# A change to a kernel

A Trainium2 kernel in Tile for eight cores. Each change is traced through the code before it is run; then its result is given, and at the end why.

## The inputs

From the reference program:

~~~python
D_MODEL = 1024
BATCH = 1
SEQ = 512
DEPTH = 2
D_FF = 4 * D_MODEL
EPS = 1e-6
NEG_BIG = -1e30
M_HEADS = 4
M_DIM = D_MODEL // 16
M_WIDTH = M_HEADS * M_DIM
M_CONV = 4
M_CHUNK = 128
A_HEADS = 4
A_DIM = D_MODEL // 16
A_WIDTH = A_HEADS * 2 * A_DIM
ROT_DIM = A_DIM // 4
ROPE_THETA = 500000.0
Q_BLOCK = 128
H_HEADS = 4
H_DK = D_MODEL // 16
H_DV = D_MODEL // 16
H_WIDTH = H_HEADS * H_DV
H_CHUNK = 64
D_MIX = M_WIDTH + A_WIDTH + H_WIDTH
M_COLS = 4 * M_WIDTH + 2 * M_HEADS
A_COLS = 3 * A_WIDTH
H_COLS = 4 * H_WIDTH
D_IN = M_COLS + A_COLS + H_COLS
kernel_name = 'hymba_style_mlstm_diffattn_hgrn2'
_drawn_inputs = setup_float32
def setup_float32(seed: int = 0) -> dict:
    key = jax.random.key(0)
    ks = jax.random.split(key, 20)
    f32 = jnp.float32
    nrm = lambda k, shp, s: jax.random.normal(k, shp, f32) * s
    f_bias = jnp.broadcast_to(jnp.linspace(3.0, 6.0, M_HEADS, dtype=f32), (DEPTH, M_HEADS))
    mlstm_gate_b = jnp.stack([nrm(ks[4], (DEPTH, M_HEADS), 0.1), f_bias + nrm(ks[5], (DEPTH, M_HEADS), 0.1)], axis=1)
    return {
        'x': jax.random.normal(ks[0], (BATCH, SEQ, D_MODEL), f32),
        'norm1_g': 1.0 + nrm(ks[1], (DEPTH, D_MODEL), 0.02),
        'w_in': nrm(ks[2], (DEPTH, D_MODEL, D_IN), D_MODEL ** -0.5),
        'mlstm_conv_w': nrm(ks[3], (DEPTH, M_CONV, 2 * M_WIDTH), M_CONV ** -0.5),
        'mlstm_gate_b': mlstm_gate_b,
        'mlstm_norm_g': 1.0 + nrm(ks[6], (DEPTH, M_DIM), 0.02),
        'diff_q_norm_g': 1.0 + nrm(ks[7], (DEPTH, A_DIM), 0.02),
        'diff_k_norm_g': 1.0 + nrm(ks[8], (DEPTH, A_DIM), 0.02),
        'diff_lambda': nrm(ks[9], (DEPTH, 4, A_DIM), 0.1),
        'diff_subln_g': 1.0 + nrm(ks[10], (DEPTH, 2 * A_DIM), 0.02),
        'hgrn_lb_param': nrm(ks[11], (DEPTH, H_HEADS * H_DK), 1.0),
        'hgrn_norm_g': 1.0 + nrm(ks[12], (DEPTH, H_DV), 0.02),
        'w_out': nrm(ks[13], (DEPTH, D_MIX, D_MODEL), D_MIX ** -0.5),
        'norm2_g': 1.0 + nrm(ks[14], (DEPTH, D_MODEL), 0.02),
        'w_up': nrm(ks[15], (DEPTH, D_MODEL, D_FF), D_MODEL ** -0.5),
        'w_down': nrm(ks[16], (DEPTH, D_FF, D_MODEL), D_FF ** -0.5),
    }
def setup_float32(seed=0):
    import zlib
    import numpy as np
    out = dict(_drawn_inputs(seed))
    spreads = {}
    factors = {'mlstm_norm_g': 8.0,
     'diff_q_norm_g': 4.968,
     'diff_k_norm_g': 4.705,
     'diff_subln_g': 4.471,
     'hgrn_lb_param': 3.101,
     'hgrn_norm_g': 8.0}
    for name, (base, spread) in spreads.items():
        noise = np.random.default_rng([zlib.crc32(name.encode()), seed]).standard_normal(out[name].shape)
        drawn = base * np.exp(spread * noise) if base else spread * noise
        out[name] = __import__('jax').numpy.asarray(drawn.astype(out[name].dtype))
    for name, factor in factors.items():
        out[name] = (out[name] * factor).astype(out[name].dtype)
    return out
def setup_inputs():
    return {k: jnp.asarray(v).astype(jnp.bfloat16) for k, v in setup_float32(0).items()}
~~~

## The kernel

This version passes the check below. Parts that the changes do not touch are left out, as marked.

~~~python
import math
import ml_dtypes
import numpy as np
import concourse.bass as bass
import concourse.tile as tile
from concourse import mybir
AF = mybir.ActivationFunctionType
ALU = mybir.AluOpType
AX = mybir.AxisListType
BF = mybir.dt.bfloat16
F32 = mybir.dt.float32
G8 = [list(range(8))]
T = 512
EPS = 1e-6
DBG = None
LEVELS = [64, 32, 16, 8, 4, 2, 1]
def input_shard_spec():
    c8 = ("core_a", "core_b", "hbm")
    return {
        "w_out": (None, None, c8),
        "w_up": (None, None, c8),
        "w_down": (None, c8, None),
    }
# ... lines 24 to 71 left out
def kernel(tc, ins, outs):
    nc = tc.nc
    C = _consts()
    pid = nc.partition_id()
    h4 = pid % 4
    def dump(name, ap):
        if DBG is not None:
            shp = list(ap.shape)
            d = nc.dram_tensor("dbg_" + name, shp, ap.dtype)
            DBG.append(("dbg_" + name, shp))
            nc.sync.dma_start(out=d[:] if len(shp) == 2 else d[:, :, :], in_=ap)
    with tc.tile_pool(name="sb", bufs=1) as sb, tc.tile_pool(name="wk", bufs=2) as wk, tc.tile_pool(
        name="ps", bufs=8, space=bass.MemoryType.PSUM
    ) as ps, tc.manual_schedule(engines={mybir.EngineType.PE, mybir.EngineType.SP}):
        nc.scalar.preload_act_table_set("natural_log_exp_and_others")
        def pt(name):
            return ps.tile([128, 512], F32, name=name, tag="b")
        def ptb(name):
            return ps.tile([128, 1024], BF, name=name, tag="b")
        V, S, PE, POOL = nc.vector, nc.scalar, nc.tensor, nc.gpsimd
        def warm(n, p):
            for _ in range(n):
                PE.matmul(p[:], cid[:], filler[:], start=True, stop=True)
        x_ap = ins["x"]
        xin = sb.tile([128, 4, 1024], BF, name="xin", tag="part")
        xo = sb.tile([128, 4, 128], BF, name="xo")
        cid = sb.tile([128, 128], BF, name="cid")
        spg = sb.tile([8, 128], BF, name="spg")
        spo = sb.tile([4, 128], BF, name="spo")
# ... lines 101 to 104 left out
        sp = sb.tile([16, 128], BF, name="sp")
        nc.vector.memset(sp[:], 0.0)
        rowp = sb.tile([1, 768], BF, name="rowp")
        nc.gpsimd.memset(rowp[:], 0.0)
        win = [sb.tile([128, 8, 514], BF, name=f"win{l}") for l in range(2)]
        wo = [sb.tile([128, 8, 128], BF, name=f"wo{l}") for l in range(2)]
        wu = [sb.tile([128, 8, 512], BF, name=f"wu{l}") for l in range(2)]
        wd = [sb.tile([128, 4, 1024], BF, name=f"wd{l}") for l in range(2)]
        cA = sb.tile([128, 384], BF, name="cA")
        cB = sb.tile([128, 17 * 128], BF, name="cB")
        cT = cB[:, 0:2048].bitcast(F32)
        trif = sb.tile([128, 128], F32, name="trif")
# ... lines 117 to 120 left out
        def load_win(l):
            w = ins["w_in"][l].rearrange("(k p) c -> p k c", p=128)
            def piece(dst, base, stride, n):
                nc.sync.dma_start(out=win[l][:, :, dst : dst + n], in_=w[:, :, bass.ds(h4 * stride + base, n)])
            return piece
        def load_win_a(l):
            piece = load_win(l)
            for j in (1, 0, 2):
                piece(128 * j, 1032 + 512 * j, 128, 128)
        def load_win_b(l):
            piece = load_win(l)
            for dst, base in (
                (0, 0), (64, 256), (128, 2568), (192, 2824), (256, 768), (320, 3336), (386, 512), (450, 3080),
            ):
                piece(dst, base, 64, 64)
            piece(384, 1024, 1, 1)
            piece(385, 1028, 1, 1)
        def load_rest(l):
            woap = ins["w_out"][l]
            nc.sync.dma_start(out=wo[l][:, 0:4, :], in_=woap[256:768, :].rearrange("(s p) c -> p s c", p=128))
            nc.sync.dma_start(out=wo[l][0:64, 4:8, :], in_=woap[0:256, :].rearrange("(s p) c -> p s c", p=64))
            nc.sync.dma_start(out=wo[l][64:128, 4:8, :], in_=woap[768:1024, :].rearrange("(s p) c -> p s c", p=64))
            nc.sync.dma_start(out=wu[l][:], in_=ins["w_up"][l].rearrange("(k p) c -> p k c", p=128))
            nc.sync.dma_start(out=wd[l][:], in_=ins["w_down"][l].rearrange("(k p) c -> p k c", p=128))
# ... lines 145 to 185 left out
        ones = sb.tile([128, 128], BF, name="ones")
        V.memset(ones[:], 1.0)
        filler = sb.tile([128, 512], BF, name="filler")
        POOL.memset(filler[:], 1.0)
        onesf = sb.tile([128, 128], F32, name="onesf")
        V.memset(onesf[:], 1.0)
        epst = sb.tile([128, 1], F32, name="epst")
        V.memset(epst[:], EPS)
        nrow = sb.tile([1, 512], F32, name="nrow")
        POOL.memset(nrow[:], -1e30)
        scol = sb.tile([128, 1], F32, name="scol")
        V.memset(scol[0:64, :], 1.0)
        V.memset(scol[64:128, :], 0.125)
        zr = sb.tile([128, 4], F32, name="zr")
# ... lines 200 to 202 left out
        gcol = sb.tile([128, 12], F32, name="gcol")
        V.tensor_copy(gcol[:, 0:8], p[:, 0:8])
        identf = sb.tile([128, 128], F32, name="identf")
        V.tensor_copy(identf[:], cid[:])
        sst = sb.tile([128, 4], F32, name="sst0")
        def first_stats():
            for b in range(4):
                xsq = wk.tile([128, 1024], BF, name="xsq", tag="xsq", bufs=1)
                S.activation(xsq[:], xin[:, b, :], AF.Square, accum_out=sst[:, b : b + 1])
        def x_tiles(nm):
            return [sb.tile([128, 8, 260], BF, name=f"x{nm}h{h}", tag=f"xall{h}", bufs=2) for h in range(2)]
        def xtok(xa, k, b):
            return xa[b // 2][:, k, 128 * (b % 2) : 128 * (b % 2) + 128]
        xall = x_tiles("0")
        xres = sb.tile([128, 512], F32, name="xres0")
        def first_res():
            p = ptb("xot")
            for b in range(4):
                PE.transpose(p[:, b * 128 : (b + 1) * 128], xo[:, b, :], cid[:])
            PE.transpose(p[:, 512:516], spo[:], cid[0:4, 0:4])
            V.tensor_copy(xres[:], p[:, 0:512])
            V.tensor_copy(gcol[:, 8:12], p[:, 512:516])
        def first_x(xlo=None):
            for k in range(8):
                p = ptb(f"xt{k}")
                g = gcol[:, k : k + 1]
                for b in range(4):
                    PE.transpose(p[:, b * 128 : (b + 1) * 128], xin[:, b, k * 128 : (k + 1) * 128], cid[:])
                for h in range(2):
                    ph = p[:, 256 * h : 256 * h + 256]
                    xh = xall[h][:, k, 0:256]
                    if xlo is not None or k % 4 == 3:
                        S.activation(xh, ph, AF.Copy, scale=g)
                    else:
                        V.tensor_scalar(xh, ph, g, None, op0=ALU.mult)
                    if xlo is not None:
                        V.scalar_tensor_tensor(xlo[h][:, k, :], ph, g, xh, op0=ALU.mult, op1=ALU.subtract)
        pc = sb.tile([128, 16], F32, name="pc")
        rb = sb.tile([128, 768], F32, name="rb")
        nlam = sb.tile([128, 2], F32, name="nlam")
        def small_cols():
            p = ptb("spt")
            PE.transpose(p[:, 0:16], sp[:], cid[0:16, 0:16])
            V.tensor_copy(pc[:], p[:, 0:16])
        def small_rows(n):
            for a in range(0, n, 512):
                m = min(512, n - a)
                p = pt("rbp")
                PE.matmul(p[:, 0:m], ones[0:1, :], rowp[:, a : a + m], start=True, stop=True)
                S.copy(rb[:, a : a + m], p[:, 0:m])
        def params_a():
# ... lines 254 to 256 left out
            lp = sb.tile([128, 4, 64], F32, name="lp")
            rl = rb[:, 0:512].rearrange("p (a two d) -> p a two d", two=2, d=64)
            POOL.tensor_tensor(lp[:], rl[:, :, 0, :], rl[:, :, 1, :], op=ALU.mult)
            ls = sb.tile([128, 4], F32, name="ls")
# ... lines 261 to 269 left out
        def lower_bound(p0, p1, shape, nm):
            mx = sb.tile(shape, F32, name=nm + "mx")
            e = [sb.tile(shape, F32, name=f"{nm}e{i}") for i in range(2)]
# ... lines 273 to 279 left out
            lb = sb.tile(shape, F32, name=nm + "lb")
            om = sb.tile(shape, F32, name=nm + "om")
            V.tensor_tensor(lb[:], e[1][:], mx[:], op=ALU.mult)
            V.tensor_tensor(om[:], e[0][:], mx[:], op=ALU.mult)
            return lb, om
        def rstd_act(out, in_, scale, eps=True):
            if eps:
                S.activation(out, in_, AF.Ln, scale=scale, bias=epst[0 : in_.shape[0], :])
            else:
                S.activation(out, in_, AF.Ln, scale=scale)
            S.activation(out, out, AF.Exp, scale=-0.5)
        def rstd_into(r, ss, power, hs=slice(0, 4)):
            S.activation(r[:, hs], ss[:, hs], AF.Ln, scale=1.0 / 1024, bias=epst[:])
            S.activation(r[:, hs], r[:, hs], AF.Exp, scale=power)
        def token_rstd(ss, nm, power):
            r = sb.tile([128, 4], F32, name="tr" + nm, tag="tr")
            rstd_into(r, ss, power)
            return r
        def diag4(cols, nm):
            d = sb.tile([128, 4, 128], F32, name="d4" + nm, tag="d4")
            V.tensor_tensor(
                d[:], identf[:].unsqueeze(1).to_broadcast([128, 4, 128]),
                cols[:].unsqueeze(2).to_broadcast([128, 4, 128]), op=ALU.mult,
            )
            return d[:].rearrange("p b t -> p (b t)")
        def rank_sum(xh, ss, h):
            V.tensor_reduce(
                ss[:, 2 * h : 2 * h + 2], xh[:, :, 256:260].rearrange("p r (a b) -> p b r a", a=2), axis=AX.XY, op=ALU.add
            )
        def project(p, w, c0, xa, h, extra=None):
            hs = slice(256 * h, 256 * h + 256)
            for k in range(8):
                PE.matmul(p[:, hs], w[:, k, c0 : c0 + 128], xa[h][:, k, 0:256], start=k == 0, stop=extra is None and k == 7)
                if extra is not None:
                    PE.matmul(p[:, hs], w[:, k, c0 : c0 + 128], extra[h][:, k, :], start=False, stop=k == 7)
        def project_tok(w, xa, b):
            p = pt("ptok")
            for k in range(8):
                PE.matmul(p[:, 0:322], xtok(xa, k, b), w[:, k, 192:514], start=k == 0, stop=k == 7)
            return p
        def mixer_a(l, xa, sst, mixT, sfx, pre=None):
            w = win[l]
            xlo = None
            if l == 0:
                xlo = [sb.tile([128, 8, 256], BF, name=f"xlo{h}", tag=f"gath{h}") for h in range(2)]
# ... lines 325 to 328 left out
            if l == 0:
# ... lines 330 to 334 left out
                rc = sb.tile([128, 4], F32, name="rc0a", tag="rc")
                rstd_into(rc, sst, -0.5)
            else:
                (pq, pk), ptoks, rc = pre
                rank_sum(xa[1], sst, 1)
                rstd_into(rc, sst, -0.5, slice(2, 4))
                project(pk, w, 128, xa, 1)
                project(pq, w, 0, xa, 1)
            e4 = sb.tile([128, 4], F32, name="e4" + sfx, tag="Ae4")
            V.tensor_scalar(e4[:], sst[:], EPS / 1024, EPS * EPS, op0=ALU.mult, op1=ALU.add)
            ed = diag4(e4, "a" + sfx)
            if l == 0:
                params_a()
            g0 = [pc[:, 2 * j + l : 2 * j + l + 1] for j in range(2)]
            us, sqs, pgs = {}, {}, {}
            for j, p_ in ((1, pk), (0, pq)):
                us[j] = wk.tile([128, 512], F32, name="qu", tag="f0", bufs=2)
                S.copy(us[j][:], p_[:])
                sqs[j] = wk.tile([128, 512], BF, name="qsq", tag="qsq", bufs=2)
                S.activation(sqs[j][:], us[j][:], AF.Square)
                pgs[j] = wk.tile([128, 128], F32, name="pg", tag="pg", bufs=2)
                POOL.tensor_scalar(pgs[j][:], perm, g0[j], None, op0=ALU.mult)
            qf = sb.tile([128, 512], F32, name="qf" + sfx, tag="Aqf")
            kf = sb.tile([128, 512], F32, name="kf" + sfx, tag="Akf")
# ... lines 359 to 363 left out
            rk = wk.tile([128, 512], F32, name="qr", tag="f3", bufs=1)
# ... lines 365 to 370 left out
            qs = sb.tile([128, 4, 2], F32, name="qs" + sfx, tag="Aqs")
# ... lines 372 to 375 left out
            for j in (1, 0):
                t1 = wk.tile([128, 512], F32, name="t1", tag="f1", bufs=2)
                V.scalar_tensor_tensor(t1[:], us[j][:], g0[j], cosT, op0=ALU.mult, op1=ALU.mult)
                t2 = wk.tile([128, 512], F32, name="t2", tag="f2", bufs=2)
# ... lines 380 to 383 left out
            v = sb.tile([128, 4, 128], BF, name="v" + sfx, tag="Av")
# ... lines 385 to 396 left out
            def scores(i, idle=0):
                n = (i + 1) * 128
                es, dgs = [], []
                for c in range(2):
# ... lines 401 to 405 left out
                    mx = wk.tile([128, 1], F32, name="mx", tag="mx", bufs=8)
                    V.tensor_reduce(mx[:], s[:, 0:n], axis=AX.X, op=ALU.max, negate=True)
                    e = wk.tile([128, 512], BF, name="e", tag="e", bufs=6)
                    sm = wk.tile([128, 1], F32, name="sm", tag="sm", bufs=8)
# ... lines 410 to 413 left out
                    dg = wk.tile([128, 128], BF, name="dgr", tag="dgr", bufs=6)
# ... lines 415 to 421 left out
            def values(i, es, dgs, idle=0):
# ... lines 423 to 429 left out
                at = wk.tile([128, 512], BF, name="at", tag="at")
# ... lines 431 to 437 left out
                osq = wk.tile([128, 128], F32, name="osq", tag="f4")
                ss = wk.tile([128, 1], F32, name="ss", tag="ss")
                S.activation(osq[:], o[:, 0:128], AF.Square, accum_out=ss[:])
                rstd_act(ss[:], ss[:], 1.0 / 128)
                tok = wk.tile([128, 128], BF, name="tok", tag="Atok")
# ... lines 443 to 445 left out
                return tok
            def out_t(i, tok):
                p = ptb("mt")
                PE.transpose(p[:, 0:128], tok[:], cid[:])
                V.tensor_copy(mixT[:, i * 128 : (i + 1) * 128], p[:, 0:128])
# ... lines 451 to 462 left out
        def mixer_b(l, xa, sst, mixT, sfx, pre=None):
            w = win[l]
            if l == 0:
                first_x()
                first_stats()
                pm, pqf = pt("pmqk"), pt("pqf")
                for p_, c0 in ((pm, 0), (pqf, 128)):
                    for h in range(2):
                        project(p_, w, c0, xa, h)
                first_res()
                rc = sb.tile([128, 4], F32, name="rc0b", tag="rc")
                rstd_into(rc, sst, -0.5)
                ptoks = []
            else:
                (pm, pqf), ptoks, rc = pre
# ... lines 478 to 480 left out
            bmask = cB[:, 1920:2048].rearrange("p (a t) -> p a t", a=4)
            negm = cB[:, 2048:2176]
            def st(shape, dt, nm, **kw):
                return sb.tile(shape, dt, name=nm + sfx, tag="B" + nm, **kw)
            rd = diag4(rc, "b" + sfx)
            x3 = st([128, 4, 192], F32, "x3")
            vh = st([128, 4, 2, 65], BF, "vh")
            gi = st([128, 4, 2], F32, "gi")
            POOL.memset(vh[:, :, :, 64:65], 1.0)
            for b in range(4):
                p = ptoks[b] if b < len(ptoks) else project_tok(w, xa, b)
                rcb = rc[:, b : b + 1]
                V.tensor_scalar(gi[:, b, :], p[:, 192:194], rcb, None, op0=ALU.mult)
                V.tensor_scalar(x3[:, b, :], p[:, 0:192], rcb, -40.0, op0=ALU.mult, op1=ALU.max)
                S.activation(vh[:, b, :, 0:64], p[:, 194:322].rearrange("p (a d) -> p a d", a=2), AF.Copy, scale=rcb)
            if l == 0:
                small_cols()
                small_rows(388)
            gb = rb[:, 384 + 2 * l : 386 + 2 * l]
            V.tensor_tensor(gi[:], gi[:], gb.unsqueeze(1).to_broadcast([128, 4, 2]), op=ALU.add)
            fx = gi[:, :, 1]
            ax = st([128, 4], F32, "ax")
# ... lines 503 to 508 left out
            V.tensor_copy(lfc[:, 0:1], zr[:, 0:1])
            V.tensor_tensor_scan(lfc[:, 1:4], lfm[:, 0:3], zr[:, 0:3], 0.0, op0=ALU.add, op1=ALU.add)
            prs = pt("prs")
            PE.matmul(prs[:], onesf[:], rd, start=True, stop=True)
            rsb = sb.tile([128, 512], F32, name="rsb" + sfx, tag="Brsb")
            S.copy(rsb[:], prs[:])
            if l == 1:
                project(pm, w, 0, xa, 1)
                project(pqf, w, 128, xa, 1)
            pF = pt("pF")
            PE.matmul(pF[:, 0:4], trif[:], lfm[:], start=True, stop=False)
            PE.matmul(pF[:, 0:4], onesf[:], lfc[:], start=False, stop=True)
            Fc = st([128, 4], F32, "Fc")
            V.tensor_copy(Fc[:], pF[:, 0:4])
            gc = st([128, 4], F32, "gc")
            V.tensor_tensor(gc[:], gi[:, :, 0], Fc[:], op=ALU.subtract)
            pr = pt("pr")
            for b in range(4):
                PE.transpose(pr[0:1, 128 * b : 128 * b + 128], gc[:, b : b + 1], identf[:])
            mrow = st([1, 512], BF, "mrow")
            V.tensor_tensor_scan(mrow[:], pr[0:1, :], nrow[:], 0.0, op0=ALU.max, op1=ALU.max)
            ub = st([128, 516], BF, "ub")
            POOL.memset(ub[:, 0:3], 0.0)
            V.tensor_tensor(ub[:, 3:515], pm[:], rsb[:], op=ALU.mult)
            dg = st([128, 4, 128], BF, "dg")
            for j in range(4):
                POOL.tensor_scalar(dg[:, j, :], cid[:], pc[:, 4 * l + j : 4 * l + j + 1], None, op0=ALU.mult)
            pcv = pt("pcv")
            for j in range(4):
                PE.matmul(pcv[:], dg[:, j, :], ub[:, j : j + 512], start=j == 0, stop=j == 3)
            L3 = st([128, 4, 192], F32, "L3")
            s3 = st([128, 4, 192], F32, "s3")
            lh = st([128, 4, 64], BF, "lh")
            ll = st([128, 4, 64], BF, "ll")
            S.activation(L3[:, :, 0:64], x3[:, :, 0:64], AF.Exp, scale=-1.0)
            S.activation(L3[:, :, 0:64], L3[:, :, 0:64], AF.Ln, bias=1.0)
            if l == 0:
                nl = L3[:, :, 0:64]
                sgn = -1.0
            else:
# ... lines 549 to 557 left out
            xc = wk.tile([128, 512], F32, name="xc", tag="f1", bufs=2)
            V.tensor_scalar(xc[:], pcv[:], -40.0, None, op0=ALU.max)
            Lc = wk.tile([128, 512], F32, name="Lc", tag="f1", bufs=2)
            S.activation(Lc[:], xc[:], AF.Exp, scale=-1.0)
            S.activation(Lc[:], Lc[:], AF.Ln, bias=1.0)
            S.activation(Lc[:], Lc[:], AF.Exp, scale=-1.0)
            qk = st([64, 512], BF, "qk")
            kb = st([64, 512], BF, "kb")
            V.scalar_tensor_tensor(kb[:], xc[64:128, :], scol[64:128, :], Lc[64:128, :], op0=ALU.mult, op1=ALU.mult)
            V.tensor_tensor(qk[:], xc[0:64, :], Lc[0:64, :], op=ALU.mult)
            xqf = wk.tile([128, 2, 256], F32, name="xqf", tag="f2", bufs=2)
            for h in range(2):
                hs, ts = slice(64 * h, 64 * h + 64), slice(256 * h, 256 * h + 256)
                for a in range(2):
                    as_ = slice(64 * a, 64 * a + 64)
                    V.tensor_tensor(xqf[hs, a, :], pqf[as_, ts], rsb[as_, ts], op=ALU.mult)
            V.tensor_scalar(xqf[:], xqf[:], -40.0, None, op0=ALU.max)
            Lq = wk.tile([128, 2, 256], F32, name="Lq", tag="f2", bufs=2)
            S.activation(Lq[:], xqf[:], AF.Exp, scale=-1.0)
            S.activation(Lq[:], Lq[:], AF.Ln, bias=1.0)
            V.tensor_tensor(Lq[:, 1, :], Lq[:, 1, :], xqf[:, 1, :], op=ALU.add)
            S.activation(Lq[:], Lq[:], AF.Exp, scale=-1.0)
            q2 = st([128, 256], BF, "q2")
            k2 = st([128, 256], BF, "k2")
            V.tensor_tensor(q2[:], Lq[:, 0, :], xqf[:, 0, :], op=ALU.mult)
            if l == 0:
                V.tensor_copy(k2[:], Lq[:, 1, :])
            else:
                V.tensor_scalar(k2[:], Lq[:, 1, :], omc[0][:], None, op0=ALU.mult)
            E = st([128, 2, 8, 128], BF, "E")
            EC = st([128, 256], BF, "EC")
            def decay(j, idle=0):
                ea, eb = pt("ea"), pt("eb")
                warm(idle, ea)
                for h in range(2):
                    c = 2 * h + j
                    hs = slice(64 * h, 64 * h + 64)
                    cols_b = 512 if j == 0 else 1024
                    for dst, co in ((ea, 0), (eb, cols_b)):
                        PE.matmul(dst[hs, :], lh[:, c, :], cB[:, co : co + 512], start=True, stop=False)
                        PE.matmul(dst[hs, :], ll[:, c, :], cB[:, co : co + 512], start=False, stop=True)
                S.activation(E[:, j, 0:4, :], ea[:].rearrange("p (a t) -> p a t", a=4), AF.Exp)
                S.activation(E[:, j, 4:8, :], eb[:].rearrange("p (a t) -> p a t", a=4), AF.Exp)
            decay(0, 4)
            pMb, pMd = pt("pMb"), pt("pMd")
            PE.matmul(pMb[:], ones[0:1, :], mrow[:], start=True, stop=True)
            PE.matmul(pMd[:], ones[0:1, :], mrow[:], start=True, stop=False)
            for b in range(4):
                PE.matmul(pMd[:, 128 * b : 128 * b + 128], cid[:], negm, start=False, stop=b == 3)
            decay(1)
            ec = pt("ec")
            SUF, INC = cB[:, 896:1024], cB[:, 1408:1536]
# ... lines 610 to 621 left out
            for j in range(4):
                n = (4 - j) * 128
                W = wk.tile([128, 512], F32, name="W", tag="f0", bufs=2)
                S.activation(W[:, 0:128], pMd[:, 128 * j : 128 * j + 128], AF.Exp, scale=-1.0, bias=gc[:, j : j + 1])
                if j < 3:
                    S.activation(W[:, 128:n], pMb[:, 128 * (j + 1) :], AF.Exp, scale=-1.0, bias=gc[:, j : j + 1])
                s = pt("pS")
                PE.matmul(s[:, 0:n], kb[:, 128 * j : 128 * j + 128], qk[:, 128 * j :], start=True, stop=True)
                P = st([128, 512], BF, f"P{j}")
                V.tensor_tensor(P[:, 0:n], s[:, 0:n], W[:, 0:n], op=ALU.mult)
# ... lines 632 to 637 left out
            X = st([128, 2, 8, 128], BF, "X")
# ... lines 639 to 647 left out
            XC = st([64, 256], BF, "XC")
            XQ = st([64, 256], BF, "XQ")
            V.tensor_tensor(XC[:], EC[0:64, :], k2[0:64, :], op=ALU.mult)
            V.tensor_tensor(XQ[:], EC[64:128, :], q2[64:128, :], op=ALU.mult)
            S.activation(L3[:, :, 64:192], x3[:, :, 64:192], AF.Exp, scale=-1.0)
            S.activation(L3[:, :, 64:192], L3[:, :, 64:192], AF.Ln, bias=1.0)
            S.activation(s3[:, :, 64:192], L3[:, :, 64:192], AF.Exp, scale=-1.0)
            sgo = st([128, 4, 64], F32, "sgo")
            POOL.tensor_tensor(
                sgo[:], s3[:, :, 64:128], rb[:, 64 * l : 64 * l + 64].unsqueeze(1).to_broadcast([128, 4, 64]), op=ALU.mult
            )
            sgg = st([128, 4, 64], F32, "sgg")
            POOL.tensor_tensor(sgg[:], s3[:, :, 128:192], x3[:, :, 128:192], op=ALU.mult)
            POOL.tensor_tensor(
                sgg[:], sgg[:], rb[:, 128 + 64 * l : 192 + 64 * l].unsqueeze(1).to_broadcast([128, 4, 64]), op=ALU.mult
            )
            tok = st([128, 4, 128], BF, "tok")
            AT = st([128, 2, 2, 128], BF, "AT")
            def intra(h):
                hs = slice(64 * h, 64 * h + 64)
                pa, pd = pt("pA"), pt("pD")
                pav = pa[:, 0:256].rearrange("p (j t) -> p j t", j=2)
                pdv = pd[:, 0:384].rearrange("p (j a t) -> p j a t", j=2, a=6)
                for j in range(2):
                    PE.matmul(pav[0:64, j, 64:128], X[hs, j, 0, 0:64], X[hs, j, 0, 64:128], start=True, stop=True)
                    for b in (0, 64):
                        PE.matmul(
                            pav[b : b + 32, j, b + 32 : b + 64], X[hs, j, 1, b : b + 32], X[hs, j, 1, b + 32 : b + 64],
                            start=True, stop=True,
                        )
                    for li in range(6):
                        for b in range(0, 128, 32):
                            bs = slice(b, b + 32)
                            if li < 5:
                                a_, b_ = X[hs, j, 2 + li, bs], X[hs, j, 2 + li, bs]
                            else:
                                a_, b_ = kv[hs, j, bs], qv[hs, j, bs]
                            PE.matmul(pdv[bs, j, li, :], a_, b_, start=True, stop=True)
                md = wk.tile([128, 2, 6, 32], F32, name="md", tag="f5", bufs=2)
                V.tensor_tensor(
                    md[:].rearrange("p j a t -> p (j a) t"), pd[:, 0:384].rearrange("p (a t) -> p a t", a=12),
                    cmask2, op=ALU.mult,
                )
                cd = wk.tile([128, 2, 32], F32, name="cd", tag="f6", bufs=2)
                V.tensor_reduce(cd[:], md[:].rearrange("p j a t -> p j t a"), axis=AX.X, op=ALU.add)
                for j in range(2):
                    V.tensor_tensor(
                        AT[:, h, j, :].rearrange("p (a t) -> p a t", a=4),
                        cd[:, j, :].unsqueeze(1).to_broadcast([128, 4, 32]), bmask, op=ALU.mult,
                    )
                S.copy(AT[0:64, h, :, 64:128], pav[0:64, :, 64:128])
                S.copy(AT[0:32, h, :, 32:64], pav[0:32, :, 32:64])
                S.copy(AT[64:96, h, :, 96:128], pav[64:96, :, 96:128])
            OB = st([128, 6, 128], BF, "OB")
            def inter(h):
                hs = slice(64 * h, 64 * h + 64)
                pb = pt("pB")
                PE.matmul(pb[:, 0:128], X[hs, 0, 7, :], X[hs, 1, 7, :], start=True, stop=True)
                S.copy(OB[:, h, :], pb[:, 0:128])
            def cross():
                pb2 = pt("pB2")
                for s in range(2):
                    PE.matmul(pb2[:, 256 * s : 256 * s + 256], XC[:, 128 * s : 128 * s + 128], XQ[:], start=True, stop=True)
                S.copy(OB[:, 2:6, :], pb2[:].rearrange("p (a t) -> p a t", a=4))
            off = {1: [(0, 0)], 2: [(2, 0), (4, 1)], 3: [(1, 2), (3, 0), (5, 1)]}
            def output(h):
                ho = pt("ho")
                for i in (2 * h, 2 * h + 1):
                    terms = [(AT[:, h, i % 2, :], i)] + [(OB[:, o_, :], s) for o_, s in off.get(i, [])]
                    for n, (a_, s) in enumerate(terms):
                        PE.matmul(
                            ho[:, 64 * (i % 2) : 64 * (i % 2) + 64], a_, vh[:, s, 1, 0:64], start=n == 0, stop=n == len(terms) - 1
                        )
                bs = slice(2 * h, 2 * h + 2)
                S.activation(osq[:, 1, bs, :], ho[:, 0:128].rearrange("p (b d) -> p b d", b=2), AF.Square)
                V.tensor_reduce(ss[:, 1, bs], osq[:, 1, bs, :], axis=AX.X, op=ALU.add)
                rstd_act(ss[:, 1, bs], ss[:, 1, bs], 1.0 / 64)
                for j in range(2):
                    b = 2 * h + j
                    V.scalar_tensor_tensor(
                        tok[:, b, 64:128], ho[:, 64 * j : 64 * j + 64], ss[:, 1, b : b + 1], sgg[:, b, :], op0=ALU.mult, op1=ALU.mult
                    )
            def out_t(h):
                p = ptb("mt")
                for j in range(2):
                    PE.transpose(p[:, j * 128 : (j + 1) * 128], tok[:, 2 * h + j, :], cid[:])
                V.tensor_copy(mixT[:, 256 * h : 256 * h + 256], p[:, 0:256])
# ... lines 735 to 754 left out
            V.tensor_tensor(ss[:, 0, :], ss[:, 0, :], dn[:], op=ALU.mult)
            V.tensor_tensor(ss[:, 0, :], ss[:, 0, :], dn[:], op=ALU.mult)
            rstd_act(ss[:, 0, :], ss[:, 0, :], 1.0 / 64)
            V.tensor_tensor(ss[:, 0, :], ss[:, 0, :], dn[:], op=ALU.mult)
            for b in range(4):
                V.scalar_tensor_tensor(tok[:, b, 0:64], mv[:, b, 0:64], ss[:, 0, b : b + 1], sgo[:, b, :], op0=ALU.mult, op1=ALU.mult)
# ... lines 761 to 765 left out
        def gather(cc, sem, dst, src):
            return cc.remote_dma_broadcast_einops(dst[:], src, remote_sem=sem, repeat="R p f -> S p R f")
        def send_x(cc, sem, xr, gain, dst, nm, h):
            xb = sb.tile([128, 260], BF, name=f"xb{nm}{h}", tag=f"xb{h}")
            sq = wk.tile([128, 256], BF, name="sq", tag="sq")
            S.activation(sq[:], xr, AF.Square)
            V.tensor_scalar(xb[:, 0:256], xr, gain, None, op0=ALU.mult)
            p = pt("pss")
            for b in range(2):
                PE.matmul(p[:, b : b + 1], sq[:, b * 128 : (b + 1) * 128], ones[:, 0:1], start=True, stop=True)
            V.tensor_copy(xb[:, 256:258], p[:, 0:2])
            V.tensor_tensor(xb[:, 258:260], p[:, 0:2], xb[:, 256:258], op=ALU.subtract)
            return gather(cc, sem, dst, xb[:])
        lbr, omr, omc = [], [], []
        pre = None
        for l in range(2):
            mixT = sb.tile([128, 512], BF, name=f"mixT{l}", tag="mixT")
# ... lines 783 to 797 left out
            HS = [slice(0, 256), slice(256, 512)]
            xres2 = sb.tile([128, 512], F32, name=f"xres2{l}", tag="xres2")
            mixall = [sb.tile([128, 8, 256], BF, name=f"mixall{l}{h}", tag=f"gath{h}") for h in range(2)]
# ... lines 801 to 814 left out
            ss2 = sb.tile([128, 4], F32, name=f"ss2{l}", tag="ss2")
            act = sb.tile([128, 4, 512], BF, name=f"act{l}", tag="act")
            part = sb.tile([128, 2, 8, 256], BF, name=f"part{l}", tag="part")
            def up(h):
                rank_sum(x2[h], ss2, h)
                for m in range(4):
                    p = pt("pup")
                    if h == 0 and m == 0:
                        warm(6, p)
# ... lines 824 to 827 left out
                    r = wk.tile([128, 256], BF, name="r", tag="r")
# ... lines 829 to 843 left out
            def reduce(h, out):
                p = pt("psum")
                for k in range(8):
                    PE.matmul(p[:, 0:256], cid[:], prt[h][:, k, :], start=k == 0, stop=k == 7)
                y = wk.tile([128, 256], F32, name="y", tag="y")
                V.tensor_tensor(y[:], p[:, 0:256], rs2[:, HS[h]], op=ALU.mult)
                V.tensor_tensor(out, y[:], xres2[:, HS[h]], op=ALU.add)
            prt = [sb.tile([128, 8, 256], BF, name=f"prt{l}{h}", tag=f"gath{h}") for h in range(2)]
            if l == 0:
                xres = sb.tile([128, 512], F32, name=f"xresn{l}", tag="xresn")
                xall = x_tiles(f"n{l}")
                sst = sb.tile([128, 4], F32, name="sst1")
# ... lines 856 to 861 left out
            with tc.collective(replica_groups=G8, shared_outs=[t[:] for t in prt] + [t[:] if l == 0 else t for t in dsts], sems=4) as cc:
                s_ = cc.sems
                def exchange(h):
                    return cc.remote_dma_broadcast_einops(prt[h][:], part[:, h, :, :], remote_sem=s_[h], rearrange="R p S f -> S p R f")
                incf = {}
                def finish(h):
                    if l == 0:
                        reduce(h, xres[:, HS[h]])
                        def send():
                            incf[h] = send_x(cc, s_[2 + h], xres[:, HS[h]], gcol[:, 11:12], xall[h], f"c{l}", h)
                        return send
                    xb = sb.tile([128, 256], BF, name=f"xf{h}", tag=f"xb{h}")
                    reduce(h, xb[:])
                    def send():
                        p = ptb("pfin")
                        for b in range(2):
                            PE.transpose(p[:, b * 128 : (b + 1) * 128], xb[:, b * 128 : (b + 1) * 128], cid[:])
                        fo = sb.tile([128, 2, 128], BF, name=f"fo{h}")
                        V.tensor_copy(fo[:], p[:, 0:256].rearrange("p (b d) -> p b d", b=2))
                        incf[h] = cc.remote_dma_broadcast_einops(
                            fin[h], fo[:], remote_sem=s_[2 + h], repeat="R p b d -> S p b (R d)"
                        )
                    return send
                def first_half():
                    rank_sum(xall[0], sst, 0)
                    rc = sb.tile([128, 4], F32, name="rc1", tag="rc")
                    rstd_into(rc, sst, -0.5, slice(0, 2))
                    pf = [pt("pre0"), pt("pre1")]
                    project(pf[0], win[1], 0, xall, 0)
                    return pf, [], rc
# ... lines 892 to 898 left out
                rs2 = sb.tile([128, 512], F32, name=f"rs2{l}", tag="rs2")
# ... lines 900 to 910 left out
                if l == 0:
                    project(pre[0][1], win[1], 128, xall, 0)
                send()
                if l == 0:
                    for b in range(2):
                        pre[1].append(project_tok(win[1], xall, b))
                cc.wait_inc(s_[3], incf[1], acquire=[dsts[1][:] if l == 0 else dsts[1]])
            if l == 0:
# ... lines 919 to 922 left out
~~~

## The check

Each version is built for the chip and then run in the instruction-level simulator with its race detector on. The run must end, and the outputs must be finite and agree with the reference within bounds. A version can fail by a data race, a semaphore race, a deadlock, NaN or inf, wrong values, a read of memory that it has not written, or a refusal by the build. The simulator fills memory that was never written with NaN and refuses most reads of bytes that still belong to an earlier tile. Tile gives a tile its slot at its first write; tiles of one tag take their slots in the order in which the code first writes them, while other ready work may be reordered; a deadlock over slots is found when the kernel is built. The race detector takes semaphore waits and drains, with what follows from them, as order. Queue order serves between TensorE's matmuls and transposes, except in the row-tile case below; on another engine it does not order a compute instruction's write after an earlier compute instruction's read, whatever the distance. It also counts as data races, when nothing orders them, two engines on one PSUM bank and 32-partition quadrant, reads included; two matmuls from different row tiles of one tiling mode into one bank and quadrant; and two Pool instructions in which different Q7 cores both read or both write the same 16 partitions, the cores being counted from each operand's start partition. A wait on an engine's compute instruction covers its earlier compute instructions. Most reads of SBUF or PSUM bytes last written under another tensor's name are refused, padding included.

## Change 1, to the kernel above

~~~diff
--- before.py
+++ after.py
@@ -312,6 +312,12 @@
                 PE.matmul(p[:, hs], w[:, k, c0 : c0 + 128], xa[h][:, k, 0:256], start=k == 0, stop=extra is None and k == 7)
                 if extra is not None:
                     PE.matmul(p[:, hs], w[:, k, c0 : c0 + 128], extra[h][:, k, :], start=False, stop=k == 7)
+        def project_half(p, w, c0, xa, h, a):
+            for k in range(8):
+                PE.matmul(
+                    p[64 * h : 64 * h + 64, 256 * a : 256 * a + 256], w[:, k, c0 : c0 + 64], xa[h][:, k, 0:256],
+                    start=k == 0, stop=k == 7,
+                )
         def project_tok(w, xa, b):
             p = pt("ptok")
             for k in range(8):
@@ -335,9 +341,11 @@
                 rc = sb.tile([128, 4], F32, name="rc0a", tag="rc")
                 rstd_into(rc, sst, -0.5)
             else:
-                (pq, pk), ptoks, rc = pre
+                (pq, _), ptoks, rc = pre
+                pk = pt("pk1")
                 rank_sum(xa[1], sst, 1)
                 rstd_into(rc, sst, -0.5, slice(2, 4))
+                project(pk, w, 128, xa, 0)
                 project(pk, w, 128, xa, 1)
                 project(pq, w, 0, xa, 1)
             e4 = sb.tile([128, 4], F32, name="e4" + sfx, tag="Ae4")
@@ -466,9 +474,11 @@
                 first_x()
                 first_stats()
                 pm, pqf = pt("pmqk"), pt("pqf")
-                for p_, c0 in ((pm, 0), (pqf, 128)):
-                    for h in range(2):
-                        project(p_, w, c0, xa, h)
+                for h in range(2):
+                    project(pm, w, 0, xa, h)
+                for h in range(2):
+                    for a in range(2):
+                        project_half(pqf, w, 128 + 64 * a, xa, h, a)
                 first_res()
                 rc = sb.tile([128, 4], F32, name="rc0b", tag="rc")
                 rstd_into(rc, sst, -0.5)
@@ -483,16 +493,22 @@
             def st(shape, dt, nm, **kw):
                 return sb.tile(shape, dt, name=nm + sfx, tag="B" + nm, **kw)
             rd = diag4(rc, "b" + sfx)
-            x3 = st([128, 4, 192], F32, "x3")
+            xg = st([128, 4, 64], F32, "xg")
+            L3 = st([128, 4, 192], F32, "L3")
             vh = st([128, 4, 2, 65], BF, "vh")
             gi = st([128, 4, 2], F32, "gi")
+            AT = st([128, 2, 2, 128], BF, "AT")
             POOL.memset(vh[:, :, :, 64:65], 1.0)
+            POOL.memset(AT[:], 0.0)
+            nrc = st([128, 4], F32, "nrc")
             for b in range(4):
                 p = ptoks[b] if b < len(ptoks) else project_tok(w, xa, b)
                 rcb = rc[:, b : b + 1]
+                V.tensor_scalar(nrc[:, b : b + 1], rcb, -1.0, None, op0=ALU.mult)
                 V.tensor_scalar(gi[:, b, :], p[:, 192:194], rcb, None, op0=ALU.mult)
-                V.tensor_scalar(x3[:, b, :], p[:, 0:192], rcb, -40.0, op0=ALU.mult, op1=ALU.max)
+                S.activation(L3[:, b, :], p[:, 0:192], AF.Exp, scale=nrc[:, b : b + 1])
                 S.activation(vh[:, b, :, 0:64], p[:, 194:322].rearrange("p (a d) -> p a d", a=2), AF.Copy, scale=rcb)
+                S.activation(xg[:, b, :], p[:, 128:192], AF.Copy, scale=rcb)
             if l == 0:
                 small_cols()
                 small_rows(388)
@@ -510,11 +526,13 @@
             V.tensor_tensor_scan(lfc[:, 1:4], lfm[:, 0:3], zr[:, 0:3], 0.0, op0=ALU.add, op1=ALU.add)
             prs = pt("prs")
             PE.matmul(prs[:], onesf[:], rd, start=True, stop=True)
-            rsb = sb.tile([128, 512], F32, name="rsb" + sfx, tag="Brsb")
-            S.copy(rsb[:], prs[:])
+            rs = st([128, 512], F32, "rs")
+            S.copy(rs[:], prs[:])
+            rsh = st([128, 256], F32, "rsh")
+            for h in range(2):
+                POOL.tensor_copy(rsh[64 * h : 64 * h + 64, :], rs[64 * h : 64 * h + 64, 256 * h : 256 * h + 256])
             if l == 1:
                 project(pm, w, 0, xa, 1)
-                project(pqf, w, 128, xa, 1)
             pF = pt("pF")
             PE.matmul(pF[:, 0:4], trif[:], lfm[:], start=True, stop=False)
             PE.matmul(pF[:, 0:4], onesf[:], lfc[:], start=False, stop=True)
@@ -522,6 +540,8 @@
             V.tensor_copy(Fc[:], pF[:, 0:4])
             gc = st([128, 4], F32, "gc")
             V.tensor_tensor(gc[:], gi[:, :, 0], Fc[:], op=ALU.subtract)
+            gk = st([128, 4], F32, "gk")
+            V.tensor_scalar(gk[:], gc[:], -0.5 * math.log(64.0), None, op0=ALU.add)
             pr = pt("pr")
             for b in range(4):
                 PE.transpose(pr[0:1, 128 * b : 128 * b + 128], gc[:, b : b + 1], identf[:])
@@ -529,18 +549,20 @@
             V.tensor_tensor_scan(mrow[:], pr[0:1, :], nrow[:], 0.0, op0=ALU.max, op1=ALU.max)
             ub = st([128, 516], BF, "ub")
             POOL.memset(ub[:, 0:3], 0.0)
-            V.tensor_tensor(ub[:, 3:515], pm[:], rsb[:], op=ALU.mult)
+            V.tensor_tensor(ub[:, 3:515], pm[:], rs[:], op=ALU.mult)
             dg = st([128, 4, 128], BF, "dg")
             for j in range(4):
                 POOL.tensor_scalar(dg[:, j, :], cid[:], pc[:, 4 * l + j : 4 * l + j + 1], None, op0=ALU.mult)
             pcv = pt("pcv")
             for j in range(4):
                 PE.matmul(pcv[:], dg[:, j, :], ub[:, j : j + 512], start=j == 0, stop=j == 3)
-            L3 = st([128, 4, 192], F32, "L3")
+            if l == 1:
+                for a in range(2):
+                    project_half(pqf, w, 128 + 64 * a, xa, 1, a)
             s3 = st([128, 4, 192], F32, "s3")
             lh = st([128, 4, 64], BF, "lh")
             ll = st([128, 4, 64], BF, "ll")
-            S.activation(L3[:, :, 0:64], x3[:, :, 0:64], AF.Exp, scale=-1.0)
+            V.tensor_scalar(L3[:, :, 0:64], L3[:, :, 0:64], 1e17, None, op0=ALU.min)
             S.activation(L3[:, :, 0:64], L3[:, :, 0:64], AF.Ln, bias=1.0)
             if l == 0:
                 nl = L3[:, :, 0:64]
@@ -563,27 +585,25 @@
             S.activation(Lc[:], Lc[:], AF.Exp, scale=-1.0)
             qk = st([64, 512], BF, "qk")
             kb = st([64, 512], BF, "kb")
-            V.scalar_tensor_tensor(kb[:], xc[64:128, :], scol[64:128, :], Lc[64:128, :], op0=ALU.mult, op1=ALU.mult)
-            V.tensor_tensor(qk[:], xc[0:64, :], Lc[0:64, :], op=ALU.mult)
+            POOL.tensor_tensor(qk[:], xc[0:64, :], Lc[0:64, :], op=ALU.mult)
+            V.tensor_tensor(kb[:], xc[64:128, :], Lc[64:128, :], op=ALU.mult)
             xqf = wk.tile([128, 2, 256], F32, name="xqf", tag="f2", bufs=2)
-            for h in range(2):
-                hs, ts = slice(64 * h, 64 * h + 64), slice(256 * h, 256 * h + 256)
-                for a in range(2):
-                    as_ = slice(64 * a, 64 * a + 64)
-                    V.tensor_tensor(xqf[hs, a, :], pqf[as_, ts], rsb[as_, ts], op=ALU.mult)
+            V.tensor_tensor(
+                xqf[:], pqf[:].rearrange("p (a t) -> p a t", a=2), rsh[:].unsqueeze(1).to_broadcast([128, 2, 256]), op=ALU.mult
+            )
             V.tensor_scalar(xqf[:], xqf[:], -40.0, None, op0=ALU.max)
+            Eq = wk.tile([128, 2, 256], F32, name="Eq", tag="f3", bufs=1)
             Lq = wk.tile([128, 2, 256], F32, name="Lq", tag="f2", bufs=2)
-            S.activation(Lq[:], xqf[:], AF.Exp, scale=-1.0)
-            S.activation(Lq[:], Lq[:], AF.Ln, bias=1.0)
-            V.tensor_tensor(Lq[:, 1, :], Lq[:, 1, :], xqf[:, 1, :], op=ALU.add)
+            S.activation(Eq[:], xqf[:], AF.Exp, scale=-1.0)
+            S.activation(Lq[:], Eq[:], AF.Ln, bias=1.0)
             S.activation(Lq[:], Lq[:], AF.Exp, scale=-1.0)
             q2 = st([128, 256], BF, "q2")
             k2 = st([128, 256], BF, "k2")
             V.tensor_tensor(q2[:], Lq[:, 0, :], xqf[:, 0, :], op=ALU.mult)
             if l == 0:
-                V.tensor_copy(k2[:], Lq[:, 1, :])
+                V.tensor_tensor(k2[:], Lq[:, 1, :], Eq[:, 1, :], op=ALU.mult)
             else:
-                V.tensor_scalar(k2[:], Lq[:, 1, :], omc[0][:], None, op0=ALU.mult)
+                V.scalar_tensor_tensor(k2[:], Lq[:, 1, :], omc[0][:], Eq[:, 1, :], op0=ALU.mult, op1=ALU.mult)
             E = st([128, 2, 8, 128], BF, "E")
             EC = st([128, 256], BF, "EC")
             def decay(j, idle=0):
@@ -599,11 +619,11 @@
                 S.activation(E[:, j, 0:4, :], ea[:].rearrange("p (a t) -> p a t", a=4), AF.Exp)
                 S.activation(E[:, j, 4:8, :], eb[:].rearrange("p (a t) -> p a t", a=4), AF.Exp)
             decay(0, 4)
-            pMb, pMd = pt("pMb"), pt("pMd")
-            PE.matmul(pMb[:], ones[0:1, :], mrow[:], start=True, stop=True)
-            PE.matmul(pMd[:], ones[0:1, :], mrow[:], start=True, stop=False)
-            for b in range(4):
-                PE.matmul(pMd[:, 128 * b : 128 * b + 128], cid[:], negm, start=False, stop=b == 3)
+            pM = [pt(f"pM{i}") for i in range(3)]
+            spot = [pM[0][:, 0:512], pM[1][:, 0:384], pM[2][:, 0:256], pM[1][:, 384:512]]
+            for j in range(4):
+                PE.matmul(spot[j], ones[0:1, :], mrow[:, 128 * j :], start=True, stop=False)
+                PE.matmul(spot[j][:, 0:128], cid[:], negm, start=False, stop=True)
             decay(1)
             ec = pt("ec")
             SUF, INC = cB[:, 896:1024], cB[:, 1408:1536]
@@ -622,9 +642,7 @@
             for j in range(4):
                 n = (4 - j) * 128
                 W = wk.tile([128, 512], F32, name="W", tag="f0", bufs=2)
-                S.activation(W[:, 0:128], pMd[:, 128 * j : 128 * j + 128], AF.Exp, scale=-1.0, bias=gc[:, j : j + 1])
-                if j < 3:
-                    S.activation(W[:, 128:n], pMb[:, 128 * (j + 1) :], AF.Exp, scale=-1.0, bias=gc[:, j : j + 1])
+                S.activation(W[:, 0:n], spot[j], AF.Exp, scale=-1.0, bias=gk[:, j : j + 1])
                 s = pt("pS")
                 PE.matmul(s[:, 0:n], kb[:, 128 * j : 128 * j + 128], qk[:, 128 * j :], start=True, stop=True)
                 P = st([128, 512], BF, f"P{j}")
@@ -649,7 +667,7 @@
             XQ = st([64, 256], BF, "XQ")
             V.tensor_tensor(XC[:], EC[0:64, :], k2[0:64, :], op=ALU.mult)
             V.tensor_tensor(XQ[:], EC[64:128, :], q2[64:128, :], op=ALU.mult)
-            S.activation(L3[:, :, 64:192], x3[:, :, 64:192], AF.Exp, scale=-1.0)
+            POOL.tensor_scalar(L3[:, :, 64:192], L3[:, :, 64:192], 1e17, None, op0=ALU.min)
             S.activation(L3[:, :, 64:192], L3[:, :, 64:192], AF.Ln, bias=1.0)
             S.activation(s3[:, :, 64:192], L3[:, :, 64:192], AF.Exp, scale=-1.0)
             sgo = st([128, 4, 64], F32, "sgo")
@@ -657,12 +675,11 @@
                 sgo[:], s3[:, :, 64:128], rb[:, 64 * l : 64 * l + 64].unsqueeze(1).to_broadcast([128, 4, 64]), op=ALU.mult
             )
             sgg = st([128, 4, 64], F32, "sgg")
-            POOL.tensor_tensor(sgg[:], s3[:, :, 128:192], x3[:, :, 128:192], op=ALU.mult)
+            POOL.tensor_tensor(sgg[:], s3[:, :, 128:192], xg[:], op=ALU.mult)
             POOL.tensor_tensor(
                 sgg[:], sgg[:], rb[:, 128 + 64 * l : 192 + 64 * l].unsqueeze(1).to_broadcast([128, 4, 64]), op=ALU.mult
             )
             tok = st([128, 4, 128], BF, "tok")
-            AT = st([128, 2, 2, 128], BF, "AT")
             def intra(h):
                 hs = slice(64 * h, 64 * h + 64)
                 pa, pd = pt("pA"), pt("pD")
@@ -690,11 +707,9 @@
                 )
                 cd = wk.tile([128, 2, 32], F32, name="cd", tag="f6", bufs=2)
                 V.tensor_reduce(cd[:], md[:].rearrange("p j a t -> p j t a"), axis=AX.X, op=ALU.add)
-                for j in range(2):
-                    V.tensor_tensor(
-                        AT[:, h, j, :].rearrange("p (a t) -> p a t", a=4),
-                        cd[:, j, :].unsqueeze(1).to_broadcast([128, 4, 32]), bmask, op=ALU.mult,
-                    )
+                for a in range(4):
+                    bs = slice(32 * a, 32 * a + 32)
+                    V.tensor_copy(AT[bs, h, :, bs], cd[bs, :, :])
                 S.copy(AT[0:64, h, :, 64:128], pav[0:64, :, 64:128])
                 S.copy(AT[0:32, h, :, 32:64], pav[0:32, :, 32:64])
                 S.copy(AT[64:96, h, :, 96:128], pav[64:96, :, 96:128])
@@ -756,8 +771,10 @@
             V.tensor_tensor(ss[:, 0, :], ss[:, 0, :], dn[:], op=ALU.mult)
             rstd_act(ss[:, 0, :], ss[:, 0, :], 1.0 / 64)
             V.tensor_tensor(ss[:, 0, :], ss[:, 0, :], dn[:], op=ALU.mult)
+            hm = st([128, 4, 64], F32, "hm")
             for b in range(4):
-                V.scalar_tensor_tensor(tok[:, b, 0:64], mv[:, b, 0:64], ss[:, 0, b : b + 1], sgo[:, b, :], op0=ALU.mult, op1=ALU.mult)
+                S.activation(hm[:, b, :], mv[:, b, 0:64], AF.Copy, scale=ss[:, 0, b : b + 1])
+            POOL.tensor_tensor(tok[:, :, 0:64], hm[:], sgo[:], op=ALU.mult)
             output(0)
             intra(1)
             out_t(0)
@@ -819,8 +836,6 @@
                 rank_sum(x2[h], ss2, h)
                 for m in range(4):
                     p = pt("pup")
-                    if h == 0 and m == 0:
-                        warm(6, p)
                     for k in range(8):
                         PE.matmul(
                             p[:, 0:256], wu[l][:, k, 128 * m : 128 * m + 128], x2[h][:, k, 0:256], start=k == 0, stop=k == 7
@@ -909,9 +924,10 @@
                 cc.wait_inc(s_[1], inc1, acquire=[prt[1][:]])
                 send = finish(1)
                 if l == 0:
-                    project(pre[0][1], win[1], 128, xall, 0)
+                    project_half(pre[0][1], win[1], 128, xall, 0, 0)
                 send()
                 if l == 0:
+                    project_half(pre[0][1], win[1], 192, xall, 0, 1)
                     for b in range(2):
                         pre[1].append(project_tok(win[1], xall, b))
                 cc.wait_inc(s_[3], incf[1], acquire=[dsts[1][:] if l == 0 else dsts[1]])
~~~

### Trace

1. The hunks, in order:
 - `project_half` is new: 64 weight columns into PSUM partitions 64h..64h+63, columns 256a..256a+255.
 - `mixer_a` for l=1 drops the second `pre` tile, takes `pk1` (tag "b") and projects both halves.
 - `mixer_b` for l=0 fills `pqf` by `project_half`.
 - `x3` becomes `xg`. `L3` and `AT` move up, `AT` is zeroed on Pool, and `nrc` is new.
 - `rsb` becomes `rs`, and two Pool copies make `rsh`. `gk` is new.
 - The l=1 `pqf` halves follow `pcv`, and `L3` is clamped by min.
 - `qk` goes to Pool, `kb` loses `scol`, `xqf` becomes one op, and `Eq` is new (tag "f3").
 - `pMb`/`pMd` become three tiles `pM`, read through `spot`. `W` takes bias `gk`.
 - The `AT` diagonal is copied, `hm` is new, and the `warm(6, p)` call goes. `first_half`'s caller projects by halves.

2. Does `project_half` place the right data? Channel rows 128+64a..128+64a+63 for token half h land at partitions 64h, columns 256a. The old code took `pqf[as_, ts]` to `xqf[hs, a, :]`, which is the same mapping. For h=0 the written quadrants are 0 and 1, for h=1 they are 2 and 3. In one h, a=1's `start=True` clears the bits of the bank for those quadrants, but the a=0 group has already had k=7, so its data stay. All eight matmuls have K=128, hence one row tile. Closed.

3. Layer 1 halves: h=0, a=0 is written before `send()`, a=1 after it, and h=1 after `pcv`. Each group closes before the next start in its quadrants. `mixer_a` no longer reads that tile and writes all of `pk1` (h=0 and h=1) before use. One more bank is live in that branch: `pq`, the discarded tile, `pk1` and two `ptoks` make 5 of 8. The rest of `mixer_a` is partly left out, so no shortage is shown.

4. `spot` shapes: j=0 is 512 in bank pM0, j=1 is 384 in pM1, j=2 is 256 in pM2, j=3 is columns 384..511 of pM1. `mrow[:, 128*j:]` has 512, 384, 256, 128 columns, which match. At j=3 `start=True` clears pM1's bits, but j=1's mask add at columns 0..127 is already issued, and TensorE writes land in issue order. The mask matmul for j=3 finds bits set at 384..511 and adds. `W[:, 0:n]` gets the masked diagonal plus the later columns, as before. PSUM holds three tiles where two stood, with `ea`, `eb`, `ec` and `pS` beside them: within eight on the printed lines.

5. Scale: `gk` is gc - 0.5 ln 64, a factor 1/8 on `W`, replacing 0.125 on the k rows. P = s*W is unchanged in value. `math` is imported.

6. Can `L3` hold inf? The exponent is -p*rc, roughly unit normal for these inputs, as `w_in` is drawn at D_MODEL ** -0.5. It stays far from 88, and min 1e17 precedes Ln. `xg` carries p*rc without the clamp at -40, which would not bind. The readers of `x3` printed are all replaced.

7. `k2`: exp(-x) times 1/(1+exp(-x)) equals the old exp(-(ln(1+exp(-x))+x)). `Eq` is fully written before `Lq` and before the product. `Eq` is 2 KiB per partition, the size of `qr` under "f3". `xqf` reads one PSUM operand and one SBUF operand, which VectorE allows.

8. `AT`: the Pool memset covers [128, 2, 2, 128]. `intra` then fills diagonal blocks at partitions 32a, and the three ScalarE copies fill the upper blocks. Untouched blocks are zero, as `bmask` made them. `AT` is not rewritten between h=0 and h=1. Values agree.

9. `hm` is written for b = 0..3 by ScalarE and then read whole by Pool; both Pool inputs are in SBUF. `qk` on Pool starts every operand at partition 0. The removed `warm` only wrote dummy data before `start=True`. These close.

10. The two copies `POOL.tensor_copy(rsh[64 * h : 64 * h + 64, :], rs[64 * h : 64 * h + 64, 256 * h : 256 * h + 256])`. For h=0, cores 0..3 serve partitions 0..63. For h=1 the operands start at 64, and the check counts cores from the operand's start: core 0 serves 64..79, core 1 80..95, up to core 3 at 112..127. The two copies touch disjoint partitions. What of their neighbours?

11. Neighbouring Pool work is full width and starts at 0: `POOL.memset(AT[:], 0.0)` before, `POOL.memset(ub[:, 0:3], 0.0)` and four `POOL.tensor_scalar(dg[:, j, :], cid[:], ...)` after. In these, core 4 serves 64..79. So core 0 (copy h=1) and core 4 (`dg`, j=0) both read 64..79, and both write 64..79. The check counts such a pair as a race, different tensors notwithstanding, since reads against reads count. The Trainium skill's GPSIMD page says consecutive Pool instructions are no barrier between cores; a wait on a completion semaphore is needed.

12. Does some wait supply the order? The copy h=1 needs `rs`, a ScalarE result from `prs`, itself from `rd` on VectorE: no Pool instruction in that chain as data. `dg` needs `cid` and `pc`; the `ub` memset needs its slot. None reads `rsh`, whose reader is VectorE's `xqf`, much later than `dg`. No byte is shared, so no data dependency asks for a Pool wait.

13. Would another order help? If Tile moves the `ub` memset or `dg` ahead of the copies, they precede `rs`'s use but still feed only `pcv` and `ub`'s consumer, neither of which is upstream of `rs`. No data dependency asks for a wait on that side either. `AT` is likewise touched again only in `intra` and `output`; a ScalarE wait on the earlier `vh` memset would not cover the later `AT` one. With both layers running this code, at least one adjacent full-width neighbour is left without a wait.

14. Weighing: numerics, PSUM groups and tile layouts follow the old values. The possible fault left is the Pool copy starting at partition 64 beside Pool instructions starting at 0, with no data dependency between them on the printed lines. It is met in layer 0 whichever neighbour comes next. The remaining doubt is whether an unseen wait happens to separate all of them. The forecast is a data race on Pool.

Verdict before the run: it fails with a data race (chance of passing: 23 in 100).

### Result

The version passed the check.

## Why change 1 passed

A near version was refused by the build:

~~~text
AssertionError: tensor_tensor: in0 and in1 cannot both be in PSUM; an instruction reads at most one non-scalar input from PSUM (copy one to SBUF first)
~~~

From that version to this one:

~~~diff
--- before.py
+++ after.py
@@ -527,4 +527,9 @@
             prs = pt("prs")
             PE.matmul(prs[:], onesf[:], rd, start=True, stop=True)
+            rs = st([128, 512], F32, "rs")
+            S.copy(rs[:], prs[:])
+            rsh = st([128, 256], F32, "rsh")
+            for h in range(2):
+                POOL.tensor_copy(rsh[64 * h : 64 * h + 64, :], rs[64 * h : 64 * h + 64, 256 * h : 256 * h + 256])
             if l == 1:
                 project(pm, w, 0, xa, 1)
@@ -541,14 +546,9 @@
             for b in range(4):
                 PE.transpose(pr[0:1, 128 * b : 128 * b + 128], gc[:, b : b + 1], identf[:])
-            prh = pt("prh")
-            for h in range(2):
-                PE.matmul(
-                    prh[64 * h : 64 * h + 64, 0:256], onesf[:, 0:64], rd[:, 256 * h : 256 * h + 256], start=True, stop=True
-                )
             mrow = st([1, 512], BF, "mrow")
             V.tensor_tensor_scan(mrow[:], pr[0:1, :], nrow[:], 0.0, op0=ALU.max, op1=ALU.max)
             ub = st([128, 516], BF, "ub")
             POOL.memset(ub[:, 0:3], 0.0)
-            V.tensor_tensor(ub[:, 3:515], pm[:], prs[:], op=ALU.mult)
+            V.tensor_tensor(ub[:, 3:515], pm[:], rs[:], op=ALU.mult)
             dg = st([128, 4, 128], BF, "dg")
             for j in range(4):
@@ -590,5 +590,5 @@
             xqf = wk.tile([128, 2, 256], F32, name="xqf", tag="f2", bufs=2)
             V.tensor_tensor(
-                xqf[:], pqf[:].rearrange("p (a t) -> p a t", a=2), prh[:, 0:256].unsqueeze(1).to_broadcast([128, 2, 256]), op=ALU.mult
+                xqf[:], pqf[:].rearrange("p (a t) -> p a t", a=2), rsh[:].unsqueeze(1).to_broadcast([128, 2, 256]), op=ALU.mult
             )
             V.tensor_scalar(xqf[:], xqf[:], -40.0, None, op0=ALU.max)
~~~

The place that could most easily have broken is the product of projected PSUM values with the broadcast reciprocal norms. `pm`, `pqf` and `prs` are all PSUM tiles. The near version multiplied `pm[:]` by `prs[:]`, and `pqf` by `prh[:, 0:256]`, so both products had two PSUM inputs. The message does not name the line; the `ub` product is likely the one met first, as it stands first in the code, and the `xqf` product breaks the same rule.

The passing version runs `S.copy(rs[:], prs[:])`, so the `ub` product reads `pm[:]` from PSUM and `rs[:]` from SBUF. The `POOL.tensor_copy(rsh[...], rs[...])` pair reads that SBUF copy, as Pool cannot access PSUM, and both ranges of `rsh` are written before `xqf` reads it. The old kernel was protected by `S.copy(rsb[:], prs[:])`.

The rule comes from the message and from the Trainium skill's PSUM page, which says a second PSUM tensor input reads as zeros without an error.

The Pool copy that starts at partition 64 was accepted. Either the detector does not count neighbours that touch other tensors' bytes, or an order that the printed lines do not show separates them; no run here tells which.

On a chip. No chip run of this version is shown, and a pass in the simulator leaves that open.

The trace in hindsight. The forecast of step 14 was wrong, and it rested on claims in steps 11 and 13 that were not shown. Step 11 set the copy with h=1 against `POOL.tensor_scalar(dg[:, j, :], cid[:], ...)` and said the race counts "different tensors notwithstanding". That was assumed. The check's words name the same 16 partitions and do not say whether the two operands must share bytes. The copies touch `rs` and `rsh`; the neighbours touch `cid`, `pc`, `dg`, `ub` and `AT`. The two copies themselves write disjoint partitions. Step 13's "at least one adjacent full-width neighbour is left without a wait" was asserted, not shown, and so was step 14's claim that the fault is met "whichever neighbour comes next".

Step 7 applied the one-PSUM-input rule to `xqf` alone. The sister line `V.tensor_tensor(ub[:, 3:515], pm[:], rs[:], op=ALU.mult)` was never checked, and `S.copy(rs[:], prs[:])` was not named as the line that closes both.

Step 6 leaned on the drawn inputs for the size of `L3`; the `min` with 1e17 that it names bounds a large finite Exp result before Ln.

To carry over. When a change merges or moves VectorE products of projected values, list the memory of both tensor inputs of each one and find the copy to SBUF. A Pool operand starting at partition 64 beside full-width Pool work on other tensors was not reported as a race in this case, which does not clear such a pair elsewhere.
